# A change to a kernel

A Trainium2 kernel in raw Bass. Each change is traced through the code before it is run; then its result is given, and at the end why.

## The inputs

From the reference program:

~~~python
D_MODEL = 2048
BATCH = 1
SEQ = 256
DEPTH = 2
CHUNK = 64
Q_BLOCK = 128
N_MIXERS = 2
RMS_EPS = 1e-6
NEG_INF = -1e30
MLA_HEADS = 16
MLA_Q_RANK = 512
MLA_KV_RANK = 512
MLA_NOPE = 128
MLA_ROPE = 64
MLA_V = 128
MLA_QK = MLA_NOPE + MLA_ROPE
MLA_IN = MLA_Q_RANK + MLA_KV_RANK + MLA_ROPE
ROPE_THETA = 10000.0
FOX_HEADS = 16
FOX_HEAD_DIM = D_MODEL // FOX_HEADS
FOX_IN = 4 * D_MODEL + FOX_HEADS
PEER_HEADS = 8
PEER_N_KEYS = 128
PEER_N_EXPERTS = PEER_N_KEYS * PEER_N_KEYS
PEER_D_KEY = 256
PEER_D_HALF = PEER_D_KEY // 2
PEER_TOPK = 16
PEER_TOKEN_BLOCK = 128
kernel_name = 'hybrid_mla_fox_peer_streaming_encoder'
_drawn_inputs = setup_inputs
def setup_inputs(seed: int = 0) -> dict:
    key = jax.random.key(seed)
    ks = jax.random.split(key, 24)
    f32 = jnp.float32
    n_a = (DEPTH + N_MIXERS - 1) // N_MIXERS
    n_b = DEPTH // N_MIXERS
    def nrm(k, shape, scale):
        return jax.random.normal(k, shape, f32) * scale
    def gain(k, shape):
        return 1.0 + 0.02 * jax.random.normal(k, shape, f32)
    x = jax.random.normal(ks[0], (BATCH, SEQ, D_MODEL), f32)
    start = jax.random.randint(ks[1], (BATCH, 1), 0, 8 * SEQ, dtype=jnp.int32)
    positions = (start + jnp.arange(SEQ, dtype=jnp.int32)[None, :]).astype(jnp.int32)
    fox_b_f = jnp.linspace(1.0, 6.0, FOX_HEADS, dtype=f32)[None, :] + 0.1 * jax.random.normal(ks[15], (n_b, FOX_HEADS), f32)
    return {
        'x': x,
        'positions': positions,
        'norm_mix_g': gain(ks[2], (DEPTH, D_MODEL)),
        'norm_ffn_g': gain(ks[3], (DEPTH, D_MODEL)),
        'mla_w_in': nrm(ks[4], (n_a, D_MODEL, MLA_IN), D_MODEL ** -0.5),
        'mla_g_qa': gain(ks[5], (n_a, MLA_Q_RANK)),
        'mla_w_qb': nrm(ks[6], (n_a, MLA_Q_RANK, MLA_HEADS * MLA_QK), MLA_Q_RANK ** -0.5),
        'mla_g_kva': gain(ks[7], (n_a, MLA_KV_RANK)),
        'mla_w_kvb': nrm(ks[8], (n_a, MLA_KV_RANK, MLA_HEADS * (MLA_NOPE + MLA_V)), MLA_KV_RANK ** -0.5),
        'mla_g_q': gain(ks[9], (n_a, MLA_QK)),
        'mla_g_k': gain(ks[10], (n_a, MLA_QK)),
        'mla_w_o': nrm(ks[11], (n_a, MLA_HEADS * MLA_V, D_MODEL), (MLA_HEADS * MLA_V) ** -0.5),
        'fox_w_in': nrm(ks[12], (n_b, D_MODEL, FOX_IN), D_MODEL ** -0.5),
        'fox_b_f': fox_b_f,
        'fox_g_q': gain(ks[13], (n_b, FOX_HEAD_DIM)),
        'fox_g_k': gain(ks[14], (n_b, FOX_HEAD_DIM)),
        'fox_w_o': nrm(ks[16], (n_b, D_MODEL, D_MODEL), D_MODEL ** -0.5),
        'peer_w_q': nrm(ks[17], (DEPTH, D_MODEL, PEER_HEADS * PEER_D_KEY), D_MODEL ** -0.5),
        'peer_sub_keys': nrm(ks[18], (DEPTH, 2, PEER_N_KEYS, PEER_D_HALF), PEER_D_HALF ** -0.5),
        'peer_u': nrm(ks[19], (DEPTH, PEER_N_EXPERTS, D_MODEL), D_MODEL ** -0.5),
        'peer_v': nrm(ks[20], (DEPTH, PEER_N_EXPERTS, D_MODEL), PEER_HEADS ** -0.5),
    }
def setup_inputs(seed=0):
    import zlib
    import numpy as np
    out = dict(_drawn_inputs(seed))
    spreads = {}
    factors = {'mla_g_qa': 2.809, 'mla_g_q': 2.806, 'mla_g_k': 2.916, 'fox_g_q': 5.53, 'fox_g_k': 5.787}
    for name, (base, spread) in spreads.items():
        noise = np.random.default_rng([zlib.crc32(name.encode()), seed]).standard_normal(out[name].shape)
        drawn = base * np.exp(spread * noise) if base else spread * noise
        out[name] = jnp.asarray(drawn.astype(out[name].dtype))
    for name, factor in factors.items():
        out[name] = (out[name] * factor).astype(out[name].dtype)
    return out
~~~

## The kernel

This version passes the check below. Parts that the changes do not touch are left out, as marked.

~~~python
from contextlib import ExitStack
import numpy as np
import concourse.bass as bass
from concourse import mybir
ALU = mybir.AluOpType
ACT = mybir.ActivationFunctionType
AX_X = mybir.AxisListType.X
F32 = mybir.dt.float32
I32 = mybir.dt.int32
U32 = mybir.dt.uint32
F32R = mybir.dt.float32r
P = 128
NB = 2
T = NB * P
D = 2048
KC = D // P
TILE = 512
CHUNK = 64
EPS = 1e-6
# ... lines 20 to 23 left out
NOPE, ROPE, VDIM = 128, 64, 128
HALF = ROPE // 2
MLA_QK = NOPE + ROPE
HEADS = 16
HD = 128
PHEADS, KEYS, TOPK = 8, 128, 16
RING = 4
SLOTS = TOPK
TWO_PI = 6.283185307179586
ROUND_MAGIC = 12582912.0
PI_A, PI_B, PI_C = 6.28125, 1.93500518798828125e-3, 3.0199159819567e-7
PI_SAFE = 3.1415925
# ... lines 36 to 42 stand in the diff
SOLO = 32
MIX1_AT = 11
CAUGHT_AT = 24
UNIT = SLOTS
WINDOW = PHEADS * SLOTS
UNITS = 2 * NB * PHEADS
PE_BANKS = 3
PE_COLS = PE_BANKS * TILE
# ... lines 51 to 54 left out
GHEADS = 8
# ... lines 56 to 67 left out
class Events:
    def __init__(self, sem, n):
        self.sem, self.n = sem, n
# ... lines 71 to 74 left out
    def done(self, eng, turn, event, back=0):
        eng.wait_ge(self.sem, self.at(turn, event) - back)
    def turn_before(self, eng, turn, event=None):
        eng.wait_ge(self.sem, self.at(turn, self.n - 1 if event is None else event) - self.n)
class Chain:
    def __init__(self, eng, sem):
        self.eng, self.sem, self.base, self.n = eng, sem, 0, 0
    def step(self, ins):
        ins.then_inc(self.sem, 1)
        self.n += 1
    def settle(self):
        self.eng.wait_ge(self.sem, self.base + self.n)
    def enter(self, i, per):
        self.outer, self.per = self.base + self.n, per
        self.base, self.n = self.outer + i * per, 0
    def leave(self, turns):
        assert self.n == self.per, (self.n, self.per)
        self.base, self.n = self.outer + turns * self.per, 0
def rows_view(w):
    return w.rearrange("(k p) n -> p k n", p=P)
def hybrid_encoder(nc, x, positions, norm_mix_g, norm_ffn_g, mla_w_in, mla_g_qa, mla_w_qb, mla_g_kva,
                   mla_w_kvb, mla_g_q, mla_g_k, mla_w_o, fox_w_in, fox_b_f, fox_g_q, fox_g_k, fox_w_o,
                   peer_w_q, peer_sub_keys, peer_u, peer_v, inv_freq, out):
    with ExitStack() as ctx:
        def sb(name, shape, dt=F32):
            return ctx.enter_context(nc.sbuf_tensor(name, shape, dt))
        def sb_and_place(name, shape):
            place = (nc.sbuf_base + 31) // 32 * 32
            return sb(name, shape), place
        def parts_over(name, place, shape):
            return nc.alloc_sbuf_tensor_at(name, [P, *shape], F32R, offset=place)
        def sem(name):
            return ctx.enter_context(nc.semaphore(name))
        resid = sb("resid", [P, NB, D])
        normed, normed_at = sb_and_place("normed", [P, NB, D])
        normedT, normedT_at = sb_and_place("normedT", [P, KC, T])
        share = sb("share", [P, NB * D])
        attnT = share[:, :].rearrange("p (k t) -> p k t", k=KC)
        wbuf, wbuf_at = sb_and_place("wbuf", [P, 2, KC, TILE])
# ... lines 114 to 117 left out
        room, room_at = sb_and_place("room", [P, 2 * RING * D])
# ... lines 119 to 130 left out
        raw_q = area(NB * TILE, b=NB)
        raw_k = area(NB * TILE, b=NB)
        raw_v = area(NB * TILE, b=NB)
        qn = area(NB * TILE, b=NB)
        kn = area(NB * TILE, b=NB)
# ... lines 136 to 140 left out
        masked = area(2 * T, r=2)
# ... lines 142 to 144 left out
        tmp_a = area(NB * 2 * ROPE, b=NB, h=2)
        tmp_b = area(NB * 2 * ROPE, b=NB, h=2)
        cqT = area(RC * T, c=RC)
        ckvT = area(RC * T, c=RC)
        rope_w = area(KC * ROPE, k=KC)
        rope_low = parts_over("rope_low", room_at + 4 * (taken[0] - KC * ROPE), [KC, ROPE])
        rope_high = parts_over("rope_high", room_at + 4 * taken[0], [KC, ROPE])
        taken[0] += KC * ROPE
# ... lines 153 to 157 left out
        ident = sb("ident", [P, P])
        gains = sb("gains", [P, P])
        mask_mla = sb("mask_mla", [P, T])
        decayT = mask_mla
        mask_fox = sb("mask_fox", [P, T])
        upto = sb("upto", [P, T])
        iota = sb("iota", [P, TOPK])
        pos_i = sb("pos_i", [P, NB], I32)
        trig = sb("trig", [P, 2 * NB * ROPE])
        cos2 = trig[:, 0:NB * ROPE].rearrange("p (b r) -> p b r", b=NB)
        sin2 = trig[:, NB * ROPE:2 * NB * ROPE].rearrange("p (b r) -> p b r", b=NB)
        w_forget = trig[:, :].rearrange("p (k n) -> p k n", k=KC)
        g_qa, g_kva = share[:, 0:Q_RANK], share[:, Q_RANK:Q_RANK + KV_RANK]
        keys_n = share[:, 1024:1024 + 4 * P].rearrange("p (m d) -> p m d", m=4)
        ang = share[:, 1536:1536 + 4 * T // 4].rearrange("p (m b f) -> p m b f", m=4, b=NB)
        g_cols = sb("g_cols", [P, 4])
        g_qrope = sb("g_qrope", [P, ROPE])
        g_krope = sb("g_krope", [P, ROPE])
        b_f = sb("b_f", [P, HEADS])
        k_rot = sb("k_rot", [P, NB, ROPE])
        fl = k_rot[:, :, :].rearrange("p b r -> p (b r)")[:, 0:6 * HEADS].rearrange("p (m h) -> p m h", m=6)
        keysT = sb("keysT", [P, 4, KEYS])
        stat = sb("stat", [P, 96])
        n_sum, n_root, n_inv = stat[:, 0:2], stat[:, 2:4], stat[:, 4:6]
        h_sum, h_root, h_inv = stat[:, 8:16], stat[:, 16:24], stat[:, 24:32]
        row_max, neg_max, row_sum, inv_sum = (stat[:, 32 + 8 * i:40 + 8 * i] for i in range(4))
# ... lines 184 to 189 stand in the diff
        work_flat = work[:, :, :].rearrange("p a b -> p (a b)")
        pick_flat = pick[:, :, :].rearrange("p c n -> p (c n)")
        pick2 = work_flat[:, 0:2 * KEYS].rearrange("p (c n) -> p c n", c=2)
        cand2 = work_flat[:, 2 * KEYS:4 * KEYS]
        onehot = work
        top_s = sb("top_s", [P, 2, TOPK])
        top_i = sb("top_i", [P, 2, TOPK], U32)
        top_if = sb("top_if", [P, 2, TOPK])
        cand = sb("cand", [P, TOPK * TOPK])
        best = sb("best", [P, TOPK])
        best_pos = sb("best_pos", [P, TOPK], U32)
        pair = sb("pair", [P, 2, TOPK], U32)
        pair_f = sb("pair_f", [P, 2 * TOPK])
        key_f = sb("key_f", [P, 2 * TOPK])
        soft = sb("soft", [P, 4])
        soft_e = sb("soft_e", [P, TOPK])
        gates = sb("gates", [P, 2, TOPK])
        index = sb("index", [P, 2, TOPK], U32)
        dots = sb("dots", [P, RING])
        acts = sb("acts", [P, 2, RING])
        diag = sb("diag", [P, RING, P])
# ... lines 211 to 241 left out
        psum = ctx.enter_context(nc.psum_tensor("psum", [P, 8, TILE], F32))
# ... lines 243 to 274 left out
        s_full, s_masked, s_neg, s_exp, pt_full, pt_done, o_full, og_done, ot_full, ot_done = (
            sem(n) for n in ("s_full", "s_masked", "s_neg", "s_exp", "pt_full", "pt_done", "o_full", "og_done",
                             "ot_full", "ot_done"))
# ... lines 278 to 303 left out
        class Attn:
            def __init__(self, layer, nh, tiles, w0, g0):
                self.layer, self.nh, self.tiles = layer, nh, tiles
                self.groups = HEADS // nh
                self.w0, self.g0 = w0, g0
                self.fox = layer == 1
                self.jobs = [(h, b) for h in range(nh) for b in range(NB)]
# ... lines 311 to 318 stand in the diff
                self.s_full = ev("s_full", nj)
                self.masked = ev("masked", nj)
                self.negated = ev("negated", nj)
                self.exped = ev("exped", nj)
                self.pt_full = ev("pt_full", nj)
                self.pt_done = ev("pt_done", nj)
                self.o_full = ev("o_full", nj)
                self.scaled = ev("scaled", nj)
                self.ot_done = ev("ot_done", nj)
# ... lines 328 to 331 left out
            def g(self, g, t):
                return self.turn(self.g0, g, t)
        W_MLA = 0
# ... lines 335 to 337 left out
        G_MLA = G_IN + 2
        mla = Attn(0, 2, 2, W_MLA, G_MLA)
# ... lines 340 to 381 left out
        def _(sp):
            def load_tile(half, number, parts):
                sp.wait_ge(w_used[half], number + 1)
                assert len(parts) == 4
                for dst, src in parts:
                    sp.dma_start(dst, src).then_inc(w_full[half], 16)
            def quarters(half, w, cols, n):
                step = w.shape[1] // 4
# ... lines 390 to 411 left out
            def small_operands():
                count = 0
                for dst, src in (
                    (pos_i[:, 0:1], positions[0:1, 0:P].rearrange("o p -> p o")),
                    (pos_i[:, 1:2], positions[0:1, P:T].rearrange("o p -> p o")),
                    (inv_row, inv_freq.broadcast_to([P, HALF])),
                    (g_cols[:, 0:1], mla_g_q[0:1, 0:NOPE].rearrange("o p -> p o")),
# ... lines 419 to 427 left out
                ):
                    sp.dma_start(dst, src).then_inc(small_loaded, 16)
# ... lines 430 to 432 left out
            sp.dma_start(rope_w, w_in[:, :, Q_RANK + KV_RANK:Q_RANK + KV_RANK + ROPE]).then_inc(rope_loaded, 16)
# ... lines 434 to 495 left out
        def _(pool):
# ... lines 497 to 559 left out
        def _(pe):
# ... lines 561 to 585 left out
            def split_gemm(n, i, width, high, low, steps=()):
                gh, gn = psum_tile_at(n, i)
                for q in range(4):
                    pe.wait_ge(unit_low, 4 * (n + 2 * i) + q + 1)
                    for b in range(NB):
                        if q == 0:
                            pe.wait_ge(evac[gh], 2 * gn + b + 1)
# ... lines 593 to 600 left out
                        if q == 3:
                            last.then_inc(g_full[gh], 1)
# ... lines 603 to 640 left out
            def qk_transposes(at, g, kind, ahead):
                src = (qn, kn)[kind]
# ... lines 643 to 653 left out
            def attention(at, g):
                nj = len(at.jobs)
                def logits(j):
                    h, b = at.jobs[j]
                    r, n = j % 2, (b + 1) * P
                    if j == 0:
                        at.t_done.done(pe, g, 3)
                    at.masked.done(pe, g, j, back=2)
                    dst = sbank(r)[:, 0:n]
                    pe.matmul(dst, qT[:, h, b * P:(b + 1) * P], kT[:, h, 0:n], start=True, stop=False)
                    if at.fox:
                        last = pe.matmul(dst, upto[0:HEADS, P:T], decay_rows[0:HEADS, bass.ds(at.nh * g + h, 1), 0:n].rearrange("p o t -> p (o t)"),
                                         start=False, stop=True)
                    else:
                        k0 = h * ROPE
                        last = pe.matmul(dst, qropeT[k0:k0 + ROPE, b * P:(b + 1) * P],
                                         kropeT[k0:k0 + ROPE, 0:n], start=False, stop=True)
                    last.then_inc(at.s_full.sem, 1)
                def probs_transposes(j):
                    h, b = at.jobs[j]
                    at.scaled.done(pe, g, j)
                    at.pt_done.done(pe, g, j, back=2)
                    at.ot_done.done(pe, g, j, back=2)
                    for k in range(b + 1):
                        last = transpose(pt_bank(j % 2)[:, k, :], probs[:, j % 2, k * P:(k + 1) * P])
                    last.then_inc(at.pt_full.sem, 1)
                def values(j):
                    h, b = at.jobs[j]
                    at.pt_done.done(pe, g, j)
                    if j == 0:
                        gh, gn = at.g(g, 1)
                        pe.wait_ge(evac[gh], 2 * gn + 4)
                    for k in range(b + 1):
                        last = pe.matmul(o_bank(j % 2), raw_k[:, k, (2 * h + 1) * P:(2 * h + 2) * P], probsT[:, j % 2, k, :],
                                         start=k == 0, stop=k == b)
                    last.then_inc(at.o_full.sem, 1)
                def one(step):
                    for lag, stage in enumerate((logits, probs_transposes, values)):
                        if 0 <= step - lag < nj:
                            stage(step - lag)
                return [lambda step=step: one(step) for step in range(nj + 2)]
# ... lines 695 to 697 left out
            def mla_products(g, t):
                (wh, wn), (gh, gn) = mla.w(g, t), mla.g(g, t)
                n = (2 * MLA_QK, 2 * (NOPE + VDIM))[t]
                def piece(b, ks):
                    if ks[0] == 0:
                        pe.wait_ge(w_full[wh], 64 * (wn + 1))
                        pe.wait_ge(evac[gh], 2 * gn + b + 1)
# ... lines 705 to 707 left out
                    if ks[-1] == RC - 1:
                        last.then_inc(g_full[gh], 1)
                return [lambda b=b, ks=ks: piece(b, ks)
                        for b in range(NB) for ks in (range(0, RC // 2), range(RC // 2, RC))]
            def release(g, t):
                (wh, wn), (gh, gn) = mla.w(g, t), mla.g(g, t)
                pe.wait_ge(g_full[gh], 2 * gn + 2)
                pe.sem_inc(w_used[wh], 1)
            def mla_groups():
# ... lines 717 to 742 left out
                for t in range(2):
                    gh, gn = mla.g(g, t)
                    pe.wait_ge(evac[gh], 2 * gn + 4)
# ... lines 746 to 933 left out
            def probs_turned(b, h):
                number = HEADS * b + h
                pe.wait_ge(s_exp, number + 1)
                pe.wait_ge(pt_done, number)
                pe.wait_ge(ot_done, max(HEADS * b + h // GHEADS * GHEADS, number - 2))
# ... lines 939 to 941 left out
            def weighted(b, h):
                number, j = HEADS * b + h, h % GHEADS
                pe.wait_ge(pt_done, number + 1)
# ... lines 945 to 951 left out
            def out_turned(b, h):
                number = HEADS * b + h
                pe.wait_ge(og_done, number + 1)
                pe.wait_ge(ot_done, number)
                pe.wait_ge(pt_done, number + (2 if h % GHEADS < GHEADS - 1 else 1))
                transpose(psum[:, 7, T:T + P], b_og[:, :]).then_inc(ot_full, 1)
            def out_eighth(b, half, e):
# ... lines 959 to 963 left out
                pe.wait_ge(ot_done, HEADS * b + 2 * e + 2)
# ... lines 965 to 1056 left out
        def _(act):
# ... lines 1058 to 1060 left out
            def square_root(dst, src, width, ready):
                return nc.scalar.activation(dst, src, ACT.Sqrt, bias=EPS, scale=1.0 / width).then_inc(ready, 1)
            def squared(p, b, junk):
                chain.step(nc.scalar.activation(junk, resid[:, b, :], ACT.Square, accum_out=n_sum[:, b:b + 1]))
                chain.settle()
                square_root(n_root[:, b:b + 1], n_sum[:, b:b + 1], D, norm_root)
# ... lines 1067 to 1087 left out
            def copy_out(gt, b, dst, n, func=ACT.Copy):
                gh, gn = gt
                act.wait_ge(g_full[gh], 2 * gn + b + 1)
                nc.scalar.activation(dst, gbank(gh, b)[:, 0:n], func).then_inc(evac[gh], 1)
            def latent():
                def copied(t, raw):
                    for b in range(NB):
                        copy_out(((G_IN + t) % 2, (G_IN + t) // 2), b, raw[:, b, :], TILE)
                def root(t):
                    act.wait_ge(lat_ss, t + 1)
                    square_root(l_root[:, 2 * t:2 * t + 2], l_sum[:, 2 * t:2 * t + 2], Q_RANK, lat_root)
# ... lines 1099 to 1101 left out
                        nc.scalar.activation((cqT, ckvT)[t][:, :, b * P:(b + 1) * P],
                                             sbank(b)[:, 0:RC * P].rearrange("p (c t) -> p c t", c=RC),
                                             ACT.Copy).then_inc(lat_done, 1)
                high_parts(S_IN + 1, qs=range(3))
                copied(0, raw_q)
                high_parts(S_IN + 1, qs=range(3, 4))
                root(0)
                turned(0)
# ... lines 1110 to 1120 stand in the diff
                if kind == 0:
                    at.s_full.turn_before(act, g)
                for b in range(NB):
                    at.t_full.done(act, g, 2 * kind + b)
                    n = at.nh
                    last = nc.scalar.activation(dst[:, 0:n, b * P:(b + 1) * P],
                                                sbank(b)[:, 0:n * P].rearrange("p (h t) -> p h t", h=n),
                                                ACT.Copy, scale=gain)
                    if not at.fox:
                        last = nc.scalar.activation((qropeT, kropeT)[kind][:, b * P:(b + 1) * P],
                                                    sbank(b)[:, n * P:(n + 1) * P], ACT.Copy)
                    last.then_inc(at.t_done.sem, 1)
            def attention_steps(at, g, between=None):
                nj = len(at.jobs)
                def exponentials(j):
                    h, b = at.jobs[j]
                    n = (b + 1) * P
                    at.negated.done(act, g, j)
                    at.pt_full.done(act, g, j, back=2)
                    nc.scalar.activation(probs[:, j % 2, 0:n], masked[:, j % 2, 0:n], ACT.Exp,
                                         bias=neg_max[:, j:j + 1],
                                         accum_out=row_sum[:, j:j + 1]).then_inc(at.exped.sem, 1)
                def probs_copy(j):
                    h, b = at.jobs[j]
                    at.pt_full.done(act, g, j)
                    at.o_full.done(act, g, j, back=2)
                    nc.scalar.activation(probsT[:, j % 2, 0:b + 1, :], pt_bank(j % 2)[:, 0:b + 1, :],
                                         ACT.Copy).then_inc(at.pt_done.sem, 1)
                def out_copy(j):
                    h, b = at.jobs[j]
                    at.o_full.done(act, g, j)
                    act.sem_inc(held["act"], 1)
                    nc.scalar.activation(attnT[:, bass.ds(at.nh * g + h, 1), b * P:(b + 1) * P], o_bank(j % 2).unsqueeze(1),
                                         ACT.Copy).then_inc(at.ot_done.sem, 1)
                def one(step):
                    if step < nj:
                        exponentials(step)
                    if 0 <= step - 1 < nj:
                        probs_copy(step - 1)
                    if 0 <= step - 2 < nj:
                        out_copy(step - 2)
                    if between:
                        between(step)
                return [lambda step=step: one(step) for step in range(nj + 2)]
            def attention(at, g, between=None):
# ... lines 1166 to 1184 stand in the diff
                copy_q(0)
                copy_kv(0)
                with act.Fori(0, mla.groups - 1) as g:
                    both_transposed(g)
                    copy_q(g + 1)
                    attention(mla, g)
                    copy_kv(g + 1)
                both_transposed(mla.groups - 1)
                attention(mla, mla.groups - 1)
# ... lines 1194 to 1259 left out
            def b_square(b, ffn):
# ... lines 1261 to 1267 left out
                square_root(n_root[:, b:b + 1], n_sum[:, b:b + 1], D, bn_root)
# ... lines 1269 to 1279 left out
            def in_copy(b, i):
                g, t = i // 4, i % 4
                act.wait_ge(stage_used, in_summed(b, i))
                src = psum[:, 3:5, :].rearrange("p k n -> p (k n)")
                if t < 2:
# ... lines 1285 to 1287 left out
                    nc.scalar.activation(b_raw[b], src, ACT.Copy).then_inc(in_evac, 1)
                elif t == 2:
# ... lines 1290 to 1293 left out
                    nc.scalar.activation(dst, src, ACT.Copy).then_inc(in_evac, 1)
                else:
                    act.wait_ge(og_done, HEADS * b + GHEADS * g)
                    nc.scalar.activation(b_gate[b], src, ACT.Sigmoid).then_inc(in_evac, 1)
# ... lines 1298 to 1316 left out
            def probs_copy(b, h):
# ... lines 1318 to 1322 left out
                nc.scalar.activation(b_probsT[:, 0:b + 1, :],
                                     psum[:, 7, 0:(1 + b) * P].rearrange("p (k t) -> p k t", k=b + 1),
                                     ACT.Copy).then_inc(pt_done, 1)
            def out_copy(b, h):
                act.wait_ge(ot_full, HEADS * b + h + 1)
                nc.scalar.activation(b_attnT[:, h, :], psum[:, 7, T:T + P], ACT.Copy).then_inc(ot_done, 1)
# ... lines 1329 to 1401 left out
            nc.scalar.activation(raw_v[0:ROPE, 0, T:2 * T], psum[0:ROPE, 6, 0:T], ACT.Copy).then_inc(rope_out, 1)
# ... lines 1403 to 1416 left out
        def _(dve):
            V = nc.vector
            chain = Chain(dve, dve_steps)
            def step(ins):
                chain.step(ins)
            def hold():
                dve.sem_inc(held["dve"], 1)
            def angles():
# ... lines 1425 to 1428 left out
                for b in range(NB):
                    step(V.tensor_scalar(ang[:, 0, b, :], inv_row, pos_f[:, b:b + 1], None, ALU.mult))
                chain.settle()
                step(V.tensor_scalar(ang[:, 1], ang[:, 0], 1.0 / TWO_PI, ROUND_MAGIC, ALU.mult, ALU.add))
                chain.settle()
                step(V.tensor_scalar(ang[:, 1], ang[:, 1], ROUND_MAGIC, None, ALU.subtract))
                for part in (PI_A, PI_B, PI_C):
                    chain.settle()
                    step(V.scalar_tensor_tensor(out=ang[:, 0], in0=ang[:, 1], scalar=-part, in1=ang[:, 0],
                                                op0=ALU.mult, op1=ALU.add))
# ... lines 1439 to 1441 left out
                step(V.scalar_tensor_tensor(out=ang[:, 1], in0=ang[:, 0], scalar=-1.0, in1=ang[:, 0],
                                            op0=ALU.mult, op1=ALU.max))
                chain.settle()
                V.tensor_scalar(ang[:, 1], ang[:, 1], -1.0, TWO_PI / 4, ALU.mult, ALU.add).then_inc(angles_ready, 1)
                step(V.tensor_scalar(g_cols[:, 0:1], g_cols[:, 0:1], MLA_QK ** -0.5, None, ALU.mult))
                step(V.tensor_scalar(g_cols[:, 2:3], g_cols[:, 2:3], HD ** -0.5, None, ALU.mult))
                step(V.tensor_scalar(g_qrope[:, :], g_qrope[:, :], MLA_QK ** -0.5, None, ALU.mult))
                dve.wait_ge(trig_ready, 1)
                step(V.tensor_scalar(sin2[:, :, 0:HALF], ang[:, 2], -1.0, None, ALU.mult))
                step(V.tensor_copy(sin2[:, :, HALF:ROPE], ang[:, 2]))
                step(V.tensor_copy(cos2[:, :, 0:HALF], ang[:, 3]))
                step(V.tensor_copy(cos2[:, :, HALF:ROPE], ang[:, 3]))
                chain.settle()
            def norm(p, b):
                dve.wait_ge(norm_root, 2 * p + b + 1)
                step(V.reciprocal(n_inv[:, b:b + 1], n_root[:, b:b + 1]))
# ... lines 1458 to 1461 left out
                V.scalar_tensor_tensor(out=normed[:, b, :], in0=resid[:, b, :], scalar=n_inv[:, b:b + 1],
                                       in1=gain_bank(p + b if p else 0).rearrange("p q n -> p (q n)"),
                                       op0=ALU.mult, op1=ALU.mult).then_inc(norm_done, 1)
# ... lines 1465 to 1475 left out
            def catch_up(at):
                if at == MIX1_AT + 1:
                    dve.wait_ge(second_used, HEADS)
                    for half in range(2):
                        cols = resid[:, 1, half * WIDE:(half + 1) * WIDE]
                        V.tensor_tensor(cols, psum[:, 4 + 2 * half:6 + 2 * half, :].rearrange("p q n -> p (q n)"),
                                        cols, ALU.add).then_inc(second_added, 1)
                if at == MIX1_AT + 4:
                    norm(1, 1)
            def sum_squares(src, junk, dst):
                return V.tensor_tensor_reduce(junk, src, src, 1.0, 0.0, ALU.mult, ALU.add, dst)
            def rotate(dst, src, b, heads, ta, tb):
                def over_heads(a):
                    return a.unsqueeze(1).broadcast_to([P, heads, a.shape[-1]])
                step(V.tensor_tensor(ta, src, over_heads(cos2[:, b, :]), ALU.mult))
                step(V.tensor_tensor(tb[:, :, 0:HALF], src[:, :, HALF:ROPE], over_heads(sin2[:, b, 0:HALF]), ALU.mult))
                step(V.tensor_tensor(tb[:, :, HALF:ROPE], src[:, :, 0:HALF], over_heads(sin2[:, b, HALF:ROPE]), ALU.mult))
                chain.settle()
                return V.tensor_tensor(dst, ta, tb, ALU.add)
            def latent():
                dve.wait_ge(rope_done, 1)
                for b in range(NB):
                    kr = raw_v[:, b, 0:ROPE]
                    step(sum_squares(kr, tmp_a[:, b, 1, :], rope_sum[:, b:b + 1]))
                    chain.settle()
                    step(V.tensor_tensor(raw_v[:, b, ROPE:2 * ROPE], kr, g_krope[:, :], ALU.mult))
                    chain.settle()
                    step(rotate(k_rot[:, b:b + 1, :], raw_v[:, b:b + 1, ROPE:2 * ROPE], b, 1,
                                tmp_a[:, b, 0:1, :], tmp_b[:, b, 0:1, :]))
                chain.settle()
                for t, (raw, g) in enumerate(((raw_q, g_qa), (raw_k, g_kva))):
                    for b in range(NB):
                        dve.wait_ge(evac[(G_IN + t) % 2], 2 * ((G_IN + t) // 2) + b + 3)
                        last = sum_squares(raw[:, b, :], (qn, kn)[t][:, b, :], l_sum[:, 2 * t + b:2 * t + b + 1])
                    last.then_inc(lat_ss, 1)
                    dve.wait_ge(lat_root, t + 1)
                    step(V.reciprocal(l_inv[:, 2 * t:2 * t + 2], l_root[:, 2 * t:2 * t + 2]))
                    chain.settle()
                    for b in range(NB):
# ... lines 1515 to 1574 stand in the diff
                def mask_and_max(j):
                    h, b = at.jobs[j]
                    n = (b + 1) * P
                    at.s_full.done(dve, g, j)
                    at.exped.done(dve, g, j, back=2)
                    hold()
                    V.tensor_tensor_reduce(masked[:, j % 2, 0:n], sbank(j % 2)[:, 0:n], mask[:, T - n:T], 1.0,
                                           LOWEST, ALU.add, ALU.max, row_max[:, j:j + 1]).then_inc(at.masked.sem, 1)
                    at.masked.done(dve, g, j)
                    V.tensor_scalar(neg_max[:, j:j + 1], row_max[:, j:j + 1], -1.0, None,
                                    ALU.mult).then_inc(at.negated.sem, 1)
                def scale(j):
                    h, b = at.jobs[j]
                    rows = probs[:, j % 2, 0:(b + 1) * P]
                    at.exped.done(dve, g, j)
                    step(V.reciprocal(inv_sum[:, j:j + 1], row_sum[:, j:j + 1]))
                    chain.settle()
                    V.tensor_scalar(rows, rows, inv_sum[:, j:j + 1], None, ALU.mult).then_inc(at.scaled.sem, 1)
                for s in range(nj + 1):
                    if s:
                        scale(s - 1)
                    if s < nj:
                        mask_and_max(s)
# ... lines 1598 to 1617 stand in the diff
            def add_projection():
                for q in range(4):
                    dve.wait_ge(first_sum, q + 1)
                    cols = resid[:, 0, q * TILE:(q + 1) * TILE]
                    V.tensor_tensor(cols, psum[:, q, :], cols, ALU.add).then_inc(first_added, 1)
            def choose(number, part):
                layer, b, p = number // (NB * PHEADS), number // PHEADS % NB, number % 2
                h = number % PHEADS
                if number < PHEADS:
                    src = pick
                else:
                    src = (scores, scores_ahead, scores)[number // PHEADS - 1][:, h * 2 * KEYS:(h + 1) * 2 * KEYS]
                    src = src.rearrange("p (c n) -> p c n", c=2)
                if part == 0:
                    if number < PHEADS:
                        dve.wait_ge(pick_ready, number + 1)
                    elif number < 2 * PHEADS:
# ... lines 1635 to 1637 left out
                    for c in range(2):
                        step(V.max(top_s[:, c, 0:8], src[:, c, :]))
                    chain.settle()
                    for c in range(2):
                        step(V.max_index(top_i[:, c, 0:8], top_s[:, c, 0:8], src[:, c, :]))
                        step(V.match_replace(pick2[:, c, :], top_s[:, c, 0:8], src[:, c, :], LOWEST))
# ... lines 1644 to 1649 left out
                if part == 1:
                    for c in range(2):
                        step(V.max_index(top_i[:, c, 8:16], top_s[:, c, 8:16], pick2[:, c, :]))
                    step(V.tensor_tensor(cand[:, :].rearrange("p (i j) -> p i j", i=TOPK),
                                         top_s[:, 0, :].unsqueeze(2).broadcast_to([P, TOPK, TOPK]),
                                         top_s[:, 1, :].unsqueeze(1).broadcast_to([P, TOPK, TOPK]), ALU.add))
                    chain.settle()
                    step(V.tensor_scalar(top_if[:, 0, :], top_i[:, 0, :], float(KEYS), None, ALU.mult))
                    step(V.tensor_scalar(top_if[:, 1, :], top_i[:, 1, :], float(layer * KEYS * KEYS), None, ALU.add))
# ... lines 1659 to 1665 left out
                    V.tensor_scalar(soft[:, 0:1], best[:, 0:1], -1.0, None, ALU.mult).then_inc(best_ready, 1)
                if part == 2:
                    step(V.max_index(best_pos[:, 8:16], best[:, 8:16], cand2[:, :]))
                    chain.settle()
                    step(V.tensor_scalar(pair[:, 0, :], best_pos[:, :], 4, None, ALU.logical_shift_right))
# ... lines 1671 to 1674 left out
                    step(V.tensor_tensor(onehot[:, :, :], pair_f[:, :].unsqueeze(2).broadcast_to([P, 2 * TOPK, TOPK]),
                                         iota[:, :].unsqueeze(1).broadcast_to([P, 2 * TOPK, TOPK]), ALU.is_equal))
                    chain.settle()
                    hot = onehot[:, :, :].rearrange("p (c k) n -> p c k n", c=2)
                    step(V.tensor_tensor(hot, hot, top_if[:, :, :].unsqueeze(2).broadcast_to([P, 2, TOPK, TOPK]),
                                         ALU.mult))
                    chain.settle()
                    step(V.tensor_reduce(key_f[:, :], onehot[:, :, :], AX_X, ALU.add))
# ... lines 1683 to 1685 left out
                    V.tensor_tensor(index[:, p, :], key_f[:, 0:TOPK], key_f[:, TOPK:2 * TOPK],
                                    ALU.add).then_inc(index_ready, 1)
                    dve.wait_ge(exp_ready, number + 1)
                    step(V.reciprocal(soft[:, 2:3], soft[:, 1:2]))
                    chain.settle()
                    V.tensor_scalar(gates[:, p, :], soft_e[:, :], soft[:, 2:3], None, ALU.mult).then_inc(gate_ready, 1)
            def dot(n):
# ... lines 1693 to 1696 left out
                V.tensor_tensor_reduce(u_ring[:, r, :], u_ring[:, r, :], normed[:, b, :], 1.0, 0.0,
                                       ALU.mult, ALU.add, dots[:, r:r + 1]).then_inc(dot_done, 1)
            def axpy(n):
# ... lines 1700 to 1705 left out
                V.scalar_tensor_tensor(out=resid[:, b, c0:D], in0=v_ring[:, r, c0:D],
                                       scalar=acts[:, 1, r:r + 1], in1=resid[:, b, c0:D],
                                       op0=ALU.mult, op1=ALU.add).then_inc(axpy_done, 1)
            def close(window):
# ... lines 1710 to 1712 left out
                V.tensor_tensor(resid[:, b, 0:PE_COLS], psum[:, 0:PE_BANKS, :].rearrange("p q n -> p (q n)"),
                                resid[:, b, 0:PE_COLS], ALU.add).then_inc(peer_added, 1)
            def b_norm(b, ffn):
# ... lines 1716 to 1719 left out
                V.scalar_tensor_tensor(out=normed[:, b, :], in0=resid[:, b, :], scalar=n_inv[:, b:b + 1],
                                       in1=gain_bank(3).rearrange("p q n -> p (q n)"),
                                       op0=ALU.mult, op1=ALU.mult).then_inc(bn_done, 1)
            def forget_sums(b):
# ... lines 1724 to 1727 left out
                V.scalar_tensor_tensor(out=fl[:, 1, :], in0=fl[:, 0, :], scalar=-1.0, in1=fl[:, 0, :],
                                       op0=ALU.mult, op1=ALU.max).then_inc(forget_in, 1)
# ... lines 1730 to 1733 left out
            def decays(b):
                dve.wait_ge(decay_full, b + 1)
                V.tensor_scalar(decayT[0:HEADS, b * P:(b + 1) * P], psum[0:HEADS, 7, 0:P], -1.0, None,
                                ALU.mult).then_inc(decay_ready, 1)
# ... lines 1738 to 1746 left out
            def qk_norm(b, g, kind):
                dve.wait_ge(qk_root, 4 * b + 2 * g + kind + 1)
                src = b_raw[b].rearrange("p (h d) -> p h d", h=GHEADS)
                step(V.reciprocal(h_inv[:, 0:GHEADS], h_root[:, 0:GHEADS]))
                chain.settle()
                V.tensor_tensor(src, src, h_inv[:, 0:GHEADS].unsqueeze(2).broadcast_to([P, GHEADS, P]),
                                ALU.mult).then_inc(qk_normed, 1)
            def mask_and_max(b, h):
# ... lines 1755 to 1757 left out
                V.tensor_tensor_reduce(b_masked[:, 0:n], psum[:, 6, 0:n], mask_fox[:, T - n:T], 1.0,
                                       LOWEST, ALU.add, ALU.max, row_max[:, c:c + 1]).then_inc(s_masked, 1)
                dve.wait_ge(s_masked, number + 1)
                V.tensor_scalar(neg_max[:, c:c + 1], row_max[:, c:c + 1], -1.0, None, ALU.mult).then_inc(s_neg, 1)
            def gated(b, h):
# ... lines 1763 to 1768 left out
                V.scalar_tensor_tensor(out=b_og, in0=psum[:, 5, 0:P], scalar=inv_sum[:, c:c + 1],
                                       in1=b_gate[b][:, j * P:(j + 1) * P],
                                       op0=ALU.mult, op1=ALU.mult).then_inc(og_done, 1)
            def out_add(b, half):
# ... lines 1773 to 1775 left out
                V.tensor_tensor(cols, psum[:, bank:bank + 2, :].rearrange("p k n -> p (k n)"), cols,
                                ALU.add).then_inc(out_added, 1)
# ... lines 1778 to 1832 left out
def kernel(**inputs):
# ... lines 1834 to 1837 left out
    def add(name, a):
# ... lines 1839 to 1848 left out
~~~

## The check

Each version is built for the chip and then run in the instruction-level simulator with its race detector on. The run must end, and the outputs must be finite and agree with the reference within bounds. A version can fail by a data race, a semaphore race, a deadlock, NaN or inf, wrong values, a read of memory that it has not written, or a refusal by the build. The simulator fills memory that was never written with NaN and refuses most reads of bytes that still belong to an earlier tile. The race detector takes semaphore waits and drains, with what follows from them, as order. Queue order serves between TensorE's matmuls and transposes, except in the row-tile case below; on another engine it does not order a compute instruction's write after an earlier compute instruction's read, whatever the distance. It also counts as data races, when nothing orders them, two engines on one PSUM bank and 32-partition quadrant, reads included; two matmuls from different row tiles of one tiling mode into one bank and quadrant; and two Pool instructions in which different Q7 cores both read or both write the same 16 partitions, the cores being counted from each operand's start partition. A wait on an engine's compute instruction covers its earlier compute instructions. Most reads of SBUF or PSUM bytes last written under another tensor's name are refused, padding included.

## Change 1, to the kernel above

~~~diff
--- before.py
+++ after.py
@@ -36,7 +36,8 @@
 ROPE_THETA = 10000.0
 MATCH_AT = 8
 CHOOSE_AT = 10
-SQUARES_AT = 4
+ROOT_STEPS = 3
+ROOT_GUESS = 1597463007.0
 LEAD = 1
 PQ_TILES = 4
 EARLY = 3
@@ -184,6 +185,7 @@
         rope_sum = stat[:, 64:66]
         l_sum, l_root, l_inv = stat[:, 68:72], stat[:, 72:76], stat[:, 76:80]
         k_sum, k_root, k_inv = stat[:, 80:84], stat[:, 84:88], stat[:, 88:92]
+        root_at, inv_at, junk_at = (16, 84), (24, 88), (12, 92)
         pick = sb("pick", [P, 2, KEYS])
         inv_row, pos_f = pick[:, 0, 0:HALF], pick[:, 1, 0:NB]
         work = sb("work", [P, 2 * TOPK, TOPK])
@@ -311,8 +313,6 @@
                 nj = len(self.jobs)
                 def ev(name, n):
                     return Events(sem(f"{name}{layer}"), n)
-                self.ss_ready = ev("ss_ready", 2)
-                self.root_ready = ev("root_ready", 2)
                 self.qk_norm = ev("qk_norm", 4)
                 self.t_full = ev("t_full", 4)
                 self.t_done = ev("t_done", 4)
@@ -1110,11 +1110,6 @@
                 copied(1, raw_k)
                 root(1)
                 turned(1)
-            def roots(at, g, kind):
-                at.ss_ready.done(act, g, kind)
-                root, total = ((h_root, h_sum), (k_root, k_sum))[kind] if not at.fox else (h_root, h_sum)
-                n = NB * at.nh
-                square_root(root[:, 0:n], total[:, 0:n], HD if at.fox else MLA_QK, at.root_ready.sem)
             def transposed(at, g, kind):
                 dst = (qT, kT)[kind]
                 gain = g_cols[:, 2 * at.fox + kind:2 * at.fox + kind + 1]
@@ -1166,19 +1161,17 @@
                 for step in attention_steps(at, g, between):
                     step()
             def mla_groups():
-                for e in (mla.root_ready, mla.t_done, mla.exped, mla.pt_done, mla.ot_done):
+                for e in (mla.t_done, mla.exped, mla.pt_done, mla.ot_done):
                     e.credit(act)
                 def copy_q(g):
                     for b in range(NB):
                         mla.qk_norm.turn_before(act, g, b)
                         copy_out(mla.g(g, 0), b, raw_q[:, b, 0:2 * MLA_QK], 2 * MLA_QK)
                 def copy_kv(g):
-                    roots(mla, g, 0)
                     mla.qk_norm.turn_before(act, g)
                     mla.o_full.turn_before(act, g)
                     for b in range(NB):
                         copy_out(mla.g(g, 1), b, raw_k[:, b, :], TILE)
-                    roots(mla, g, 1)
                 def both_transposed(g):
                     for kind in range(2):
                         transposed(mla, g, kind)
@@ -1515,60 +1508,83 @@
                         V.scalar_tensor_tensor(out=(qn, kn)[t][:, b, :], in0=raw[:, b, :],
                                                scalar=l_inv[:, 2 * t + b:2 * t + b + 1], in1=g[:, :],
                                                op0=ALU.mult, op1=ALU.mult).then_inc(lat_norm, 1)
-            def head_norms(at, g, kind, part=None):
+            def head_squares(at, g, kind):
                 raw, dst = ((raw_q, qn), (raw_k, kn))[kind]
-                total, root, inv = ((h_sum, h_root, h_inv), (k_sum, k_root, k_inv))[kind] if not at.fox else (
-                    h_sum, h_root, h_inv)
-                nh = at.nh
-                gh, gn = at.g(g, kind)
-                for b in range(NB if part != 1 else 0):
+                total = (h_sum, k_sum)[kind]
+                nh, (gh, gn) = at.nh, at.g(g, kind)
+                for b in range(NB):
                     dve.wait_ge(evac[gh], 2 * gn + b + 3)
                     at.t_full.turn_before(dve, g, 2 * kind + b)
                     for h in range(nh):
-                        if at.fox:
-                            src = raw[:, b, h * P:(h + 1) * P]
-                        elif kind == 0:
+                        if kind == 0:
                             src = raw[:, b, h * MLA_QK:(h + 1) * MLA_QK]
                         else:
                             src = raw[:, b, 2 * h * P:(2 * h + 1) * P]
-                        last = sum_squares(src, dst[:, b, h * src.shape[-1]:(h + 1) * src.shape[-1]], total[:, b * nh + h:b * nh + h + 1])
-                        if not at.fox and kind:
-                            step(last)
-                if not at.fox and kind and part != 1:
-                    chain.settle()
-                    last = V.tensor_tensor(total[:, 0:2 * nh].rearrange("p (b h) -> p b h", b=NB),
-                                           total[:, 0:2 * nh].rearrange("p (b h) -> p b h", b=NB),
-                                           rope_sum.unsqueeze(2).broadcast_to([P, NB, nh]), ALU.add)
-                if part != 1:
-                    last.then_inc(at.ss_ready.sem, 1)
-                if part == 0:
-                    return
-                at.root_ready.done(dve, g, kind)
-                step(V.reciprocal(inv[:, 0:2 * nh], root[:, 0:2 * nh]))
-                chain.settle()
+                        step(sum_squares(src, dst[:, b, h * src.shape[-1]:(h + 1) * src.shape[-1]],
+                                         total[:, b * nh + h:b * nh + h + 1]))
+                chain.settle()
+                if kind:
+                    step(V.tensor_tensor(total[:, 0:2 * nh].rearrange("p (b h) -> p b h", b=NB),
+                                         total[:, 0:2 * nh].rearrange("p (b h) -> p b h", b=NB),
+                                         rope_sum.unsqueeze(2).broadcast_to([P, NB, nh]), ALU.add))
+                    chain.settle()
+            def root_guess(kind):
+                at0 = (8, 80)[kind]
+                total, mean, inv, junk = (stat[:, a:a + 4] for a in (at0, root_at[kind], inv_at[kind], junk_at[kind]))
+                step(V.tensor_scalar(mean, total, 1.0 / MLA_QK, EPS, ALU.mult, ALU.add))
+                chain.settle()
+                step(V.tensor_scalar(junk.bitcast(U32), mean.bitcast(U32), 1, None, ALU.logical_shift_right))
+                chain.settle()
+                step(V.tensor_scalar(inv, junk.bitcast(U32), -1.0, ROOT_GUESS, ALU.mult, ALU.add))
+                chain.settle()
+                step(V.tensor_copy(inv.bitcast(U32), inv))
+                chain.settle()
+            def root_step(kind):
+                mean, inv, junk = (stat[:, a:a + 4] for a in (root_at[kind], inv_at[kind], junk_at[kind]))
+                step(V.scalar_tensor_tensor(out=junk, in0=inv, scalar=-0.5, in1=inv, op0=ALU.mult, op1=ALU.mult))
+                chain.settle()
+                step(V.tensor_tensor(junk, junk, mean, ALU.mult))
+                chain.settle()
+                step(V.scalar_tensor_tensor(out=inv, in0=junk, scalar=1.5, in1=inv, op0=ALU.add, op1=ALU.mult))
+                chain.settle()
+            def head_scaled(at, g, kind, b):
+                raw, dst = ((raw_q, qn), (raw_k, kn))[kind]
+                inv, nh = (h_inv, k_inv)[kind], at.nh
+                def per_head(n):
+                    return inv[:, b * nh:(b + 1) * nh].unsqueeze(2).broadcast_to([P, nh, n])
+                nope = dst[:, b, 0:nh * P].rearrange("p (h d) -> p h d", h=nh)
+                rope = dst[:, b, nh * P:nh * P + nh * ROPE].rearrange("p (h d) -> p h d", h=nh)
+                if kind == 0:
+                    src = raw[:, b, 0:nh * MLA_QK].rearrange("p (h d) -> p h d", h=nh)
+                    step(V.tensor_tensor(nope, src[:, :, 0:NOPE], per_head(NOPE), ALU.mult))
+                    step(V.tensor_tensor(rope, src[:, :, NOPE:MLA_QK], per_head(ROPE), ALU.mult))
+                    chain.settle()
+                    step(V.tensor_tensor(rope, rope, g_qrope[:, :].unsqueeze(1).broadcast_to([P, nh, ROPE]), ALU.mult))
+                    chain.settle()
+                    rotate(rope, rope, b, nh, tmp_a[:, b], tmp_b[:, b]).then_inc(at.qk_norm.sem, 1)
+                else:
+                    src = raw[:, b, :].rearrange("p (h d) -> p h d", h=nh)
+                    step(V.tensor_tensor(nope, src[:, :, 0:NOPE], per_head(NOPE), ALU.mult))
+                    V.tensor_tensor(rope, k_rot[:, b, :].unsqueeze(1).broadcast_to([P, nh, ROPE]),
+                                    per_head(ROPE), ALU.mult).then_inc(at.qk_norm.sem, 1)
+            def head_norms(at, g, kind):
+                head_squares(at, g, kind)
+                root_guess(kind)
+                for _ in range(ROOT_STEPS):
+                    root_step(kind)
                 for b in range(NB):
-                    def per_head(n):
-                        return inv[:, b * nh:(b + 1) * nh].unsqueeze(2).broadcast_to([P, nh, n])
-                    if at.fox:
-                        V.tensor_tensor(dst[:, b, :].rearrange("p (h d) -> p h d", h=nh),
-                                        raw[:, b, :].rearrange("p (h d) -> p h d", h=nh), per_head(P),
-                                        ALU.mult).then_inc(at.qk_norm.sem, 1)
-                        continue
-                    nope = dst[:, b, 0:nh * P].rearrange("p (h d) -> p h d", h=nh)
-                    rope = dst[:, b, nh * P:nh * P + nh * ROPE].rearrange("p (h d) -> p h d", h=nh)
-                    if kind == 0:
-                        src = raw[:, b, 0:nh * MLA_QK].rearrange("p (h d) -> p h d", h=nh)
-                        step(V.tensor_tensor(nope, src[:, :, 0:NOPE], per_head(NOPE), ALU.mult))
-                        step(V.tensor_tensor(rope, src[:, :, NOPE:MLA_QK], per_head(ROPE), ALU.mult))
-                        chain.settle()
-                        step(V.tensor_tensor(rope, rope, g_qrope[:, :].unsqueeze(1).broadcast_to([P, nh, ROPE]), ALU.mult))
-                        chain.settle()
-                        rotate(rope, rope, b, nh, tmp_a[:, b], tmp_b[:, b]).then_inc(at.qk_norm.sem, 1)
-                    else:
-                        src = raw[:, b, :].rearrange("p (h d) -> p h d", h=nh)
-                        step(V.tensor_tensor(nope, src[:, :, 0:NOPE], per_head(NOPE), ALU.mult))
-                        V.tensor_tensor(rope, k_rot[:, b, :].unsqueeze(1).broadcast_to([P, nh, ROPE]),
-                                        per_head(ROPE), ALU.mult).then_inc(at.qk_norm.sem, 1)
+                    head_scaled(at, g, kind, b)
+            def query_norm_part(at, g, s):
+                if s == 0:
+                    head_squares(at, g, 0)
+                elif s == 1:
+                    root_guess(0)
+                    root_step(0)
+                elif s == 2:
+                    for _ in range(ROOT_STEPS - 1):
+                        root_step(0)
+                else:
+                    head_scaled(at, g, 0, s - 3)
             def attention(at, g, between=None):
                 nj = len(at.jobs)
                 mask = mask_fox if at.fox else mask_mla
@@ -1598,20 +1614,16 @@
                     if between:
                         between(s)
             def groups(at):
-                for e in (at.ss_ready, at.qk_norm, at.masked, at.negated, at.scaled):
+                for e in (at.qk_norm, at.masked, at.negated, at.scaled):
                     e.credit(dve)
                 nj = len(at.jobs)
-                per = 2 + nj if at.fox else 2 + nj + 4 + NB * (3 + 3) + NB
+                root = 4 + 3 * ROOT_STEPS
+                per = nj + (nj + root + NB * 6) + (nj + 1 + root + NB)
                 for kind in range(2):
                     head_norms(at, 0, kind)
                 with dve.Fori(0, at.groups - 1) as g:
                     chain.enter(g, per)
-                    if at.fox:
-                        attention(at, g)
-                        head_norms(at, g + 1, 0)
-                    else:
-                        attention(at, g, lambda s: s == SQUARES_AT and head_norms(at, g + 1, 0, part=0))
-                        head_norms(at, g + 1, 0, part=1)
+                    attention(at, g, lambda s: query_norm_part(at, g + 1, s))
                     head_norms(at, g + 1, 1)
                 chain.leave(at.groups - 1)
                 attention(at, at.groups - 1)
~~~

### Trace

1. The diff, hunk by hunk.
- Constants: `SQUARES_AT` goes, `ROOT_STEPS = 3` and `ROOT_GUESS` come.
- `stat` columns: `root_at` (16, 84), `inv_at` (24, 88), `junk_at` (12, 92).
- `Attn`: the semaphores `ss_ready` and `root_ready` go.
- ScalarE: `roots` goes, with its calls in `copy_kv` and the credit of `root_ready`.
- VectorE: `head_norms` splits into `head_squares`, `root_guess`, `root_step`, `head_scaled`; `query_norm_part` spreads the query norm over s = 0..4.
- `groups`: the credit of `ss_ready` goes, `per` is new, the fox branch goes.

2. Does `per` match the steps of one trip? nh = 2, NB = 2, nj = 4.
- `scale`: 1 step × 4 = 4.
- Query: squares 4, `root_guess` 4, `root_step` 3 × 3 = 9, `head_scaled` 2 + 1 + 3 (`rotate`) = 6 per block, 12. Total 29.
- Key: squares 4, rope add 1, root 13, 1 per block = 2. Total 20.
- Sum 53. The formula with `root` = 13 gives 4 + 29 + 20 = 53, so the assert in `leave` holds.
`between(s)` runs for s in `range(nj + 1)` = 0..4, so `head_scaled` gets b = 0 at s = 3 and b = 1 at s = 4. Trips g = 0..6 norm groups 1..7.

3. Do the columns collide? `stat` has 96 columns. Query: total 8:12 (`h_sum[:, 0:4]`), junk 12:16, mean 16:20, inv 24:28, which is `h_inv[:, 0:4]` as `head_scaled` reads it. Key: total 80:84, mean 84:88, inv 88:92 (`k_inv`), junk 92:96, the last columns. `row_max` to `inv_sum` lie in 32:64, `rope_sum` in 64:66, `l_*` in 68:80. Each of mean, junk and inv is written before its first read, always under the name `stat`. No overlap.

4. Values. Take mean = 1.0, bits 0x3F800000. The shift gives 0x1FC00000 = 532676608. The next instruction reads it as uint32, converts to fp32 and forms 1597463007 − 532676608 = 1064786399. The copy to uint32 stores about 0x3F7759DF, which is 0.966 as fp32. The Trainium skill, "VectorE: DVE Perf Modes", states that integer operands are converted to fp32 and are exact only below 2^24; at this size the spacing is 64 to 128, a relative error near 1e-5 in the guess. `root_step` forms inv × (1.5 − 0.5 × inv² × mean), the Newton step for 1/sqrt. The error goes 3.4e-2, 1.7e-3, 4.6e-6, then fp32 rounding. Mean is at least `EPS`, so everything stays finite.

5. Legality. The shift has uint32 in and out and an integer amount, like the shift on `best_pos`. The uint32-to-fp32 `tensor_scalar` has arithmetic ops only, like the one writing `top_if`. All operands are SBUF, 4-byte, starting at partition 0. `tensor_copy(inv.bitcast(U32), inv)` overlaps exactly, element on element; the perf-mode warning concerns partial overlap. Nothing here points to a refusal.

6. Order inside the root chain. Every step in `root_guess` and `root_step` is followed by `chain.settle()`, so each read of mean, junk or inv follows a wait on its writer. The settle after the squares precedes the read of total, and the next group's squares follow many settles past that read.

7. Who orders the new write of `h_inv` after its last reads? The readers are the two `per_head` products of `head_scaled`, kind 0, both steps followed by `chain.settle()`. Closed by that line.

8. The same question for `k_inv`. Its last reader is the unstepped `V.tensor_tensor(rope, k_rot..., per_head(ROPE), ...).then_inc(at.qk_norm.sem, 1)` for b = 1. The next writer is `root_guess(1)` one group later. Between them lie the steps of `scale` and of the query norm with their settles, and a wait on an engine's compute instruction covers its earlier compute instructions. In the prologue kind 1 is written once only. The write is ordered.

9. `tmp_a`, `tmp_b`, `qn`. The final add in `rotate` reads `tmp_a[:, b]` unstepped; the next write comes a group later, after the key norm's settles. The squares use `qn[:, b]` as junk behind `at.t_full.turn_before(dve, g, 2 * kind + b)`. For group 1, b = 0, that is event 0 of group 0, the transposes of that block. For b = 1 it is event 1. `head_scaled` writes the same block later on the same engine.

10. Waits lost on VectorE. `root_ready.done` ordered the reciprocal after ScalarE's root; that data now comes from VectorE. `raw_q` and `raw_k` reads stay behind `dve.wait_ge(evac[gh], 2 * gn + b + 3)`, unchanged.

11. Waits lost on ScalarE. `ss_ready.done(act, g, 0)` stood before `copy_kv`'s write of `raw_k`. Readers of the old `raw_k` are VectorE's key norm, covered by `mla.qk_norm.turn_before(act, g)` (event 3 of the previous group), and `values`, covered by `mla.o_full.turn_before(act, g)`. `raw_q` keeps `qk_norm.turn_before(act, g, b)`, and `qk_norm` still counts q0, q1, k0, k1 per group.
For g = 0 those waits are met by credits. Is the first `copy_kv(0)` still behind `latent`'s reads of `raw_k`? Its source is a product over `ckvT`, which comes from the transposes of `kn`, written by the instruction that last reads `raw_k` and increments `lat_norm`. `copy_out` waits on `g_full`. The rest of the product and of its waits, lines 705 to 707 and 717 to 742, is left out.
`ss_ready.done(act, g, 1)` stood before `both_transposed(g)`, whose `t_full.done` follows the transposes of the normed blocks, so it implied nothing extra. The last old wait is likewise outrun by `negated.done` in the final attention.

12. Deadlock: the query squares move from s = 4 to s = 0. In trip g = 0 VectorE runs `mask_and_max(0)`, then needs the evacuation of q tile 1 and `t_full` of group 0. ScalarE's order is `both_transposed(g)`, `copy_q(g + 1)`, `attention`, so the copy precedes every exponential. It needs `qk_norm` of group 0, already given, and `g_full` of the group 1 q product. The cycle would close if TensorE issued both blocks of that product only after an attention step needing `masked(1)` or `scaled(0)`. The unchanged ScalarE order excludes that for `scaled(0)`: it needs `exponentials(0)`, which stands behind `copy_q(g + 1)`. For `masked(1)`: the first TensorE wait on it is `logits(3)` in step 3, after `probs_transposes(0)` in step 1, which waits on `scaled(0)`. So the product is issued before step 1's transposes, ahead of anything needing later VectorE work. `logits(2)` needs only `masked(0)`. The argument repeats for g = 3 and for g = 6, which norms group 7.

13. The earlier query `qk_norm` events release TensorE's transposes of group g + 1 sooner. They land in `sbank(b)`, shared with the logits. Previously those events followed all `mask_and_max` calls of group g. Now b = 0 fires at s = 3, after `mask_and_max(3)` in the same iteration, since `between(s)` comes last. So event 0 still follows the last VectorE read of both logit banks, and a wait on it covers them. `copy_q(g + 2)` is released sooner too, but only past the reads of `raw_q[:, b]`. `scale(3)` now follows event 0; it touches `probs`, guarded by `scaled`.

14. The key norm waits on `copy_kv(g + 1)`, which follows ScalarE's attention; that needs only `scale(3)`, issued before. No cycle.

15. Weighing. Counts agree, columns are disjoint, the root is accurate, and each removed wait has a surviving cover. The riskiest new access is TensorE's earlier write of `sbank(0)` on `qk_norm` event 0; the placement of `between(s)` after `mask_and_max(s)` with `head_scaled(at, g, 0, s - 3)` closes it. The forecast is a pass.

Verdict before the run: it passes the check (chance of passing: 77 in 100).

### Result

The version passed the check. It also gave the right result on a Trainium2 chip.

## Why change 1 passed

A near version read memory that it had not written, or went out of bounds:

~~~text
RuntimeError: Attempt to read data for sbuf tensor stat_bits_55 (id: 33) accessed memory that's potentially conflicting with
  - stat (line 101, 
~~~

From that version to this one:

~~~diff
--- before.py
+++ after.py
@@ -179,6 +179,5 @@
         fl = k_rot[:, :, :].rearrange("p b r -> p (b r)")[:, 0:6 * HEADS].rearrange("p (m h) -> p m h", m=6)
         keysT = sb("keysT", [P, 4, KEYS])
-        stat, stat_at = sb_and_place("stat", [P, 96])
-        stat_bits = nc.alloc_sbuf_tensor_at("stat_bits", [P, 96], U32, offset=stat_at)
+        stat = sb("stat", [P, 96])
         n_sum, n_root, n_inv = stat[:, 0:2], stat[:, 2:4], stat[:, 4:6]
         h_sum, h_root, h_inv = stat[:, 8:16], stat[:, 16:24], stat[:, 24:32]
@@ -1535,11 +1534,9 @@
                 step(V.tensor_scalar(mean, total, 1.0 / MLA_QK, EPS, ALU.mult, ALU.add))
                 chain.settle()
-                step(V.tensor_scalar(stat_bits[:, junk_at[kind]:junk_at[kind] + 4],
-                                     stat_bits[:, root_at[kind]:root_at[kind] + 4], 1, None, ALU.logical_shift_right))
-                chain.settle()
-                step(V.tensor_scalar(inv, stat_bits[:, junk_at[kind]:junk_at[kind] + 4], -1.0, ROOT_GUESS,
-                                     ALU.mult, ALU.add))
-                chain.settle()
-                step(V.tensor_copy(stat_bits[:, inv_at[kind]:inv_at[kind] + 4], inv))
+                step(V.tensor_scalar(junk.bitcast(U32), mean.bitcast(U32), 1, None, ALU.logical_shift_right))
+                chain.settle()
+                step(V.tensor_scalar(inv, junk.bitcast(U32), -1.0, ROOT_GUESS, ALU.mult, ALU.add))
+                chain.settle()
+                step(V.tensor_copy(inv.bitcast(U32), inv))
                 chain.settle()
             def root_step(kind):
~~~

The change replaces ScalarE's root with a bit-level guess on VectorE, so the same columns of `stat` are written as fp32 and read as uint32. That reinterpretation is where it could most easily break. The rule comes from the check's description: most reads of bytes last written under another tensor's name are refused.

The near version laid a second tensor, `stat_bits`, over the same address with `alloc_sbuf_tensor_at`. `mean` is written under `stat` by `V.tensor_scalar(mean, total, 1.0 / MLA_QK, EPS, ...)`, and the shift then read those columns under `stat_bits`. The message names a read of `stat_bits_55` conflicting with `stat`; it names no instruction, and the shift, being the first such read, is likely the one. The `chain.settle()` between them orders the pair but does not change the name.

The passing version reads `mean.bitcast(U32)` and `junk.bitcast(U32)` and writes `inv.bitcast(U32)`, all views of `stat`, so writer and reader share one name. The near version's addresses and waits are the same, so the refusal looks like the checker's bookkeeping; no run of that version on a chip is shown.

The rest holds by count: `per` is 4 + 29 + 20 = 53 steps, and three Newton steps reach fp32 rounding.

The trace in hindsight. Step 3 decided it: mean, junk and inv are written before reading, "always under the name `stat`"; steps 2 and 6 closed the count and the order inside the root chain.

Step 4 is false in "this size the spacing is 64 to 128": 532676608 lies below 2^29, where fp32 spacing is 32, and 1064786399 has spacing 64; 128 applies to `ROOT_GUESS`, so the range is 32 to 128.

Steps 11, 12 and 13 rested on left-out TensorE lines: the waits of the products, their issue order, and the body of `qk_transposes`. The pass settles those doubts for the check, and the chip run shows that the uint32 operands of step 5 build and give the right result.

To carry over. When a change reads fp32 bytes as integer bits, check the tensor name under which those bytes were last written: the check accepts a `bitcast` view of the same tensor and refuses most reads through a second tensor allocated at that address, if that second tensor did not write those bytes last.
